# A change to a kernel

A Trainium2 kernel in raw Bass. Each change is traced through the code before it is run; then its result is given, and at the end why.

## The inputs

From the reference program:

~~~python
D_MODEL = 1024
BATCH = 1
SEQ = 1024
DEPTH = 2
CTX_LEN = 256
GRID_W = 64
N_MIXERS = 3
ROPE_BASE = 10000.0
EPS = 1e-6
BLOCK = 128
A_HEADS = 16
A_KV_HEADS = 4
A_GROUP = A_HEADS // A_KV_HEADS
A_HEAD_DIM = D_MODEL // A_HEADS
A_WIDTH = A_HEADS * A_HEAD_DIM
A_KV_WIDTH = A_KV_HEADS * A_HEAD_DIM
A_IN = 2 * A_WIDTH + 2 * A_KV_WIDTH
WINDOW = 128
B_HEADS = 16
B_NOPE = 64
B_ROPE = 32
B_V = 64
B_Q_LORA = D_MODEL // 2
B_KV_LORA = D_MODEL // 4
B_WIDTH = B_HEADS * B_V
B_IN = B_Q_LORA + B_KV_LORA + B_ROPE + B_WIDTH
C_INNER = 2 * D_MODEL
C_HEAD_DIM = 64
C_HEADS = C_INNER // C_HEAD_DIM
C_GROUPS = 4
C_HPG = C_HEADS // C_GROUPS
C_STATE = 128
C_CONV_K = 3
C_CHUNK = 128
C_CONV_DIM = C_INNER + 2 * C_GROUPS * C_STATE
C_IN = C_INNER + C_CONV_DIM + 2 * C_HEADS
DT_MIN = 1e-3
DT_MAX = 1e-1
F32 = jnp.float32
PLE_DIM = 256
RET_HEADS = 4
RET_HEAD_DIM = 128
SB_HEADS = 4
SB_HEAD_DIM = 128
RET_WIDTH = RET_HEADS * RET_HEAD_DIM
SB_WIDTH = SB_HEADS * SB_HEAD_DIM
def setup_inputs(seed=0):
    out = dict(first_inputs(seed))
    for name, value in second_inputs(seed + 1).items():
        if name != "x":
            out[name + "_2"] = value
    return out
def setup_inputs(seed=0):
    import zlib
    import numpy as np
    out = dict(_drawn_inputs(seed))
    spreads = {}
    factors = {'ctx': 3.677,
     'ada_b': 6.358,
     'norm_g': 8.0,
     'a_sink': 8.0,
     'b_q_norm': 8.0,
     'b_w_uq': 3.401,
     'b_kv_norm': 8.0,
     'rwkv_w1_2': 21.515,
     'rwkv_w2_2': 8.0,
     'rwkv_a0_2': 4.103,
     'rwkv_a1_2': 3.935,
     'rwkv_a2_2': 3.957,
     'rwkv_lnx_bias_2': 8.0}
    for name, (base, spread) in spreads.items():
        noise = np.random.default_rng([zlib.crc32(name.encode()), seed]).standard_normal(out[name].shape)
        drawn = base * np.exp(spread * noise) if base else spread * noise
        out[name] = __import__('jax').numpy.asarray(drawn.astype(out[name].dtype))
    for name, factor in factors.items():
        out[name] = (out[name] * factor).astype(out[name].dtype)
    return out
~~~

## The kernel

This version passes the check below. Parts that the changes do not touch are left out, as marked.

~~~python
import math
from contextlib import ExitStack, contextmanager
import numpy as np
import concourse.bass as bass
from concourse import mybir
from concourse.alu_op_type import AluOpType as ALU
F32 = mybir.dt.float32
ACT = mybir.ActivationFunctionType
AX = mybir.AxisListType
P = 128
D = 1024
KD = D // P
CTX_TILES, X_TILES = 2, 8
# ... lines 14 to 94 left out
    def did(self, instruction, signal=None):
# ... lines 96 to 115 left out
    def __init__(self, nc, mem, name, core, x, bank, gain, shift, rows, final=None):
        sem = lambda n: nc.alloc_semaphore(f"{name}_{n}")
        self.core, self.x, self.bank, self.gain, self.shift, self.final = core, x, bank, gain, shift, final
# ... lines 119 to 156 left out
    def __init__(self, nc, mem, name, core, gain, shift, psum, one_row=False, hT=None):
        self.gain, self.shift, self.psum = gain, shift, psum
# ... lines 159 to 209 left out
        self.psum = mem.enter_context(nc.psum_tensor("psum", [P, 8 * BANK], F32))
# ... lines 211 to 224 left out
def thin_product(pe, bank, left, right, done, second_half=None):
# ... lines 226 to 355 left out
        self.core, self.a, self.rows_out = core, a, rows_out
# ... lines 357 to 362 left out
        self.bank, self.col_bank = core.banks(0), core.banks(1)
# ... lines 364 to 422 left out
        core, part = self.core, 2 * KD
# ... lines 424 to 440 left out
def window_qkv(nc, core, a, qT, kT, v, w_q, q_in, x_in, hT, hT_dram, mask, mask_in, sink_rows, sink_in):
    name = "wq"
    NT, H, KV = ALL_TILES, A_HEADS, A_KV * A_DIM
# ... lines 444 to 595 left out
def window_attend(nc, core, a, qT, kT, v, o, mask, mask_in, sink_rows, sink_in, prefetch):
# ... lines 597 to 604 left out
    with ExitStack() as mem:
# ... lines 606 to 611 left out
        (sink_made, s_made, s_read, neg_made, p_made, pT_made, pT_moved, fifth_made, fifth_moved, pv_made, oT_moved,
         over_steps, over_made, back_read) = (nc.alloc_semaphore(f"{name}_{n}") for n in (
             "sink_made", "s_made", "s_read", "neg_made", "p_made", "pT_made", "pT_moved", "fifth_made", "fifth_moved",
             "pv_made", "oT_moved", "over_steps", "over_made", "back_read"))
# ... lines 616 to 623 left out
        with nc.Block() as block:
# ... lines 625 to 628 left out
            def _(act):
# ... lines 630 to 644 left out
                for u in range(U + BACK):
# ... lines 646 to 650 left out
                    if u >= 5 and j == 0 and w < U // 4:
# ... lines 652 to 656 left out
                        act.activation(oT[:, w % 2, :, :], o_bank.rearrange("p (j q) -> p j q", j=4), ACT.Copy).then_inc(oT_moved, 1)
            @block.vector
            def _(dve):
# ... lines 660 to 691 left out
                def normed(u):
# ... lines 693 to 695 left out
                    dve.tensor_tensor(out, fifth_bank[:, 2 * P:3 * P].rearrange("p (b d) -> p b d", b=2),
                                      fan(total[:, t % 2, 2 * p:2 * p + 2], A_DIM), ALU.mult).then_inc(back_read, 1)
# ... lines 698 to 717 left out
            def _(pe):
                def scores(u):
                    t, p = tile(u), pair(u)
                    if u:
                        pe.wait_ge(s_read, 2 * u)
                    runs, at = [], 0
                    for k in tiles(u):
                        if runs and runs[-1][0] + runs[-1][1] == k and at % BANK:
                            runs[-1][1] += 1
                        else:
                            runs.append([k, 1, at])
                        at += P
                    for k, n, at in runs:
                        for b in range(2):
                            rows = slice(b * A_DIM, (b + 1) * A_DIM)
                            last = pe.matmul(s_banks[b][:, at:at + n * P], qT[rows, p, t * P:(t + 1) * P], kT[rows, p // 4, k * P:(k + n) * P],
                                             start=True, stop=True)
                    last.then_inc(s_made, 1)
# ... lines 736 to 743 left out
                def sixth_bank(u):
                    if u >= 2:
                        pe.wait_ge(fifth_moved, sum(fifths[:u - 1]))
                    if u > BACK:
                        pe.wait_ge(back_read, u - BACK)
# ... lines 749 to 751 left out
                    if u >= BACK:
                        n = u - BACK
                        pe.wait_ge(oT_moved, n // 4 + 1)
                        last = pe.transpose(fifth_bank[:, 2 * P:3 * P], oT[:, (n // 4) % 2, n % 4, :], core.ident)
                    last.then_inc(fifth_made, 1)
                def values(u):
                    p = pair(u)
                    pe.wait_ge(pT_moved, 2 * u + 2)
                    if fifths[u]:
                        pe.wait_ge(fifth_moved, sum(fifths[:u + 1]))
                    if u >= 4 and u % 4 == 0:
                        pe.wait_ge(oT_moved, u // 4)
                    for n, k in enumerate(tiles(u)):
                        for b in range(2):
                            rows, g = slice(b * A_DIM, (b + 1) * A_DIM), (p // 4) * 2 + b
                            last = pe.matmul(o_bank[rows, (p % 4) * P:(p % 4 + 1) * P], v[:, k, g * A_DIM:(g + 1) * A_DIM], pT[:, u % 2, b, n, :],
                                             start=(n == 0), stop=(n == len(tiles(u)) - 1))
                    last.then_inc(pv_made, 1)
                for u in range(U + BACK):
                    if u < U:
                        scores(u)
# ... lines 773 to 776 left out
                    if 2 <= u <= U + 1:
                        values(u - 2)
# ... lines 779 to 872 left out
def latent_gate_and_project(nc, core, o, w_gate, w_gate_in, t1, first_in, w_later, hT, hT_dram, w_out, gate_row, final, following):
# ... lines 874 to 876 left out
    with ExitStack() as mem:
# ... lines 878 to 884 left out
        (b22_in, pair1_in, pair2_in, pair3_in, gate_in, wo_in, scaled, t1_made, t2_made, t3_made, t4_made, silu12_made, silu22_made, silu21_made,
         og11_made, og12_made, og22_made, og21_made, ogT_made, ogT_read, x11_made, x12_made, x22_made, x21_made) = (
            nc.alloc_semaphore(f"{name}_{n}") for n in (
# ... lines 888 to 897 left out
        ahead = Ahead(nc, mem, f"{name}_next", core, core.x[:, CTX_TILES, :], core.banks(4, 2), norm_columns[:, :], None, [o[:, n, :] for n in range(2)], final_gain[:, :])
        with nc.Block() as block:
            @block.sync
            def _(sp):
# ... lines 902 to 908 left out
                sp.dma_start(final_gain[:, :], final[0].partition_broadcast(P)).then_inc(ahead.constants_in, 16)
                sp.dma_start(norm_columns[:, :], columns_of(final[1]), allow_slow_non_contiguous=True).then_inc(ahead.constants_in, 16)
# ... lines 911 to 961 left out
            def _(act):
# ... lines 963 to 988 left out
                ahead.act(act, (x12_made, 1))
            @block.vector
            def _(dve):
# ... lines 992 to 1053 left out
                for j in range(PAIRS, J):
                    c11(j)
                    if j == J - 1:
                        ahead.dve_scale(dve, 2)
                        pair(j, nothing, lambda: ahead.dve_columns(dve, (seven.made4, J - 1)), nothing)
# ... lines 1059 to 1061 left out
            def _(pe):
# ... lines 1063 to 1086 left out
                for j in range(J):
# ... lines 1088 to 1098 left out
                    if j == J - 1:
                        ahead.pe_transpose(pe)
# ... lines 1101 to 1111 left out
def window_gate_and_project(nc, core, a, o, w0, w0_in, w_gate, hT, hT_dram, w_out, rows, next_gain, next_shift, following):
# ... lines 1113 to 1120 left out
    with ExitStack() as mem:
# ... lines 1122 to 1128 left out
        (b12_in, b22_in, pair1_in, pair2_in, pair3_in, pair4_in, gate_in, wo_in, wo21_in, wo12_in, t1_made, t2_made, t3_made, t4_made, silu12_made, silu22_made, silu21_made,
         og11_made, og12_made, og22_made, og21_made, ogT_made, ogT_read, times_made, x11_made, x12_made, x22_made, x21_made) = (
            nc.alloc_semaphore(f"{name}_{n}") for n in (
# ... lines 1132 to 1145 left out
        ahead = Ahead(nc, mem, f"{name}_next", core, core.x[:, CTX_TILES, :], core.banks(0, 2), next_gain, next_shift, [o[:, n, :] for n in range(2)])
        with nc.Block() as block:
# ... lines 1148 to 1236 left out
            def _(act):
# ... lines 1238 to 1266 left out
                ahead.act(act, (x12_made, NEXT_PAIR + 1))
            @block.vector
            def _(dve):
# ... lines 1270 to 1319 left out
                for j in range(J):
# ... lines 1321 to 1328 left out
                    if j == J - 1:
                        later.dve_sums(dve, CHUNKS - 1)
                        later.dve_columns(dve)
                        ahead.dve_scale(dve, 0)
# ... lines 1333 to 1346 left out
                    if j == J - 1:
                        dve.wait_ge(later.modulated, 2)
                        ahead.dve_columns(dve, (seven.made4, J - 1))
# ... lines 1350 to 1354 left out
            def _(pe):
# ... lines 1356 to 1387 left out
                for j in range(J):
# ... lines 1389 to 1402 left out
                    if j == J - 1:
                        pe.wait_ge(later.modulated, 2)
                        pe.wait_ge(later.sums_made, len(later.gates))
                        ahead.pe_transpose(pe)
# ... lines 1407 to 1422 left out
def latent_projections(nc, core, a, q_dram, qr_dram, k_dram, kr_dram, v_dram, hT, hT_dram, w_cq, w_cq_in, pair0, pair0_in):
# ... lines 1424 to 1453 left out
    with ExitStack() as mem:
# ... lines 1455 to 1475 left out
        with nc.Block() as block:
# ... lines 1477 to 1701 left out
            def _(pe):
# ... lines 1703 to 1738 left out
                def values(i):
                    at = slice((i % GROUP) * P, (i % GROUP + 1) * P)
                    for half in range(2):
                        bank = free(ring_at[("v", i, half)])
                        for k in range(VB):
                            last = pe.matmul(bank.rearrange("p (h d) -> p h d", h=H // 2), cT[:, group_of(i) % 2, QB + k, at],
                                             w_v[:, k, half * (H // 2):(half + 1) * (H // 2), :],
                                             start=(k == 0), stop=(k == VB - 1))
                        last.then_inc(ring_made, 1)
# ... lines 1748 to 1769 left out
                for s in range(STEPS + 1):
# ... lines 1771 to 1780 left out
                    if s >= 1:
# ... lines 1782 to 1784 left out
                        values(s - 1)
# ... lines 1786 to 1794 left out
def latent_attention(nc, core, q_dram, qr_dram, k_dram, kr_dram, v_dram, o, pair0, prefetch):
# ... lines 1796 to 1805 left out
    with ExitStack() as mem:
# ... lines 1807 to 1815 left out
        kr_in, s_made, top_made, neg_made, p_made, pT_made, o_made, oT_moved, back_made, inverse_made, back_read = (
            nc.alloc_semaphore(f"{name}_{n}") for n in (
                "kr_in", "s_made", "top_made", "neg_made", "p_made", "pT_made", "o_made", "oT_moved", "back_made", "inverse_made", "back_read"))
        s_banks, pT_banks, o_banks = [core.banks(n) for n in range(4)], [core.banks(4 + n) for n in range(TURNS)], [core.banks(7)[:, n * 2 * P:(n + 1) * 2 * P] for n in range(2)]
        slot = lambda g: (g // GROUPS_OF_PAIR) % 2
        tile = lambda g: 2 * (g % GROUPS_OF_PAIR)
        def operands(g):
            s = slot(g)
            if g < GROUPS_OF_PAIR:
                return tuple(pair0[n] for n in ("q", "k", "qr", "kr", "v"))
            return qT[:, s, :], kT[:, s, :], qr[:, s, :], kr[:, :], v[:, s, :, :]
        with nc.Block() as block:
            @block.sync
            def _(sp):
                values_of = v_dram.rearrange("(t p) n -> p t n", p=P)
                def load(p):
                    slot = p % 2
                    done = pair_in[slot]
                    both = lambda t: t[2 * p:2 * p + 2].rearrange("h d t -> (h d) t")
                    sp.dma_start(qT[:, slot, :], both(q_dram)).then_inc(done, 16)
                    sp.dma_start(kT[:, slot, :], both(k_dram)).then_inc(done, 16)
                    for h in range(2):
                        for i in range(2):
                            rows = slice(unit(h, i) * B_ROPE, (unit(h, i) + 1) * B_ROPE)
                            sp.dma_start(qr[rows, slot, :], qr_dram[2 * p + h]).then_inc(done, 16)
                    sp.dma_start(v[:, slot, :, :], values_of[:, :, 2 * p * B_V:(2 * p + 2) * B_V]).then_inc(done, 16)
                load(1)
                for n in range(4):
                    sp.dma_start(kr[n * B_ROPE:(n + 1) * B_ROPE, :], kr_dram).then_inc(kr_in, 16)
                load(2)
                sp.wait_ge(o_made, 2 * GROUPS_OF_PAIR)
                prefetch(sp)
                for p in range(3, PAIRS):
                    sp.wait_ge(o_made, 2 * GROUPS_OF_PAIR * (p - 1))
                    load(p)
            @block.scalar
            def _(act):
                one_table(act)
                def exp(g, j):
                    act.wait_ge(neg_made, 2 * g + j // 2 + 1)
                    act.activation(s_sb[:, g % 2, j, :], s_sb[:, g % 2, j, :], ACT.Exp, bias=negm[:, g % 2, j:j + 1],
                                   accum_out=total[:, g % 2, j:j + 1]).then_inc(p_made, 1)
                def move(g, f):
                    h, at = f // (FILLS // 2), f % (FILLS // 2)
                    act.wait_ge(pT_made, FILLS * g + f + 1)
                    if g and at == 0:
                        act.wait_ge(o_made, 2 * (g - 1) + h + 1)
                    turn = (FILLS * g + f) % TURNS
                    act.activation(pT[:, h, at * BANK:(at + 1) * BANK], pT_banks[turn], ACT.Copy).then_inc(pT_moved[turn], 1)
                exp(0, 0)
                exp(0, 1)
                for g in range(G):
                    move(g, 0)
                    move(g, 1)
                    exp(g, 2)
                    for n in range(2, 5):
                        move(g, n)
                    exp(g, 3)
                    for n in range(5, 8):
                        move(g, n)
                    if g + 1 < G:
                        exp(g + 1, 0)
                    move(g, 8)
                    move(g, 9)
                    if g + 1 < G:
                        exp(g + 1, 1)
            @block.vector
            def _(dve):
                def read_scores(g, c, j):
                    if c == 0 and g >= 2:
                        dve.wait_ge(pT_made, FILLS * (g - 1))
                    dve.wait_ge(s_made, NC * g + c + 1)
                    cols = CHUNKS[c]
                    dve.tensor_scalar(s_sb[:, g % 2, j, cols], s_banks[j][:, 0:cols.stop - cols.start], SCALE, NEG, ALU.mult, ALU.max,
                                      accum_out=smax[:, g % 2, j, c:c + 1]).then_inc(s_read[j % 2], 1)
                def maxima(g, h):
                    rows = slice(2 * h, 2 * h + 2)
                    for i in range(2):
                        dve.wait_ge(s_read[i], 2 * (NC * g + NC - 1) + h + 1)
                    dve.tensor_reduce(top[:, g % 2, rows], smax[:, g % 2, rows, :], mybir.AxisListType.X, ALU.max).then_inc(top_made, 1)
                    dve.wait_ge(top_made, 2 * g + h + 1)
                    dve.tensor_scalar(negm[:, g % 2, rows], top[:, g % 2, rows], -1.0, None, ALU.mult).then_inc(neg_made, 1)
                def evacuate(g, h):
                    dve.wait_ge(o_made, 2 * g + h + 1)
                    if g:
                        dve.wait_ge(back_made, 2 * (g - 1) + h + 1)
                    dve.tensor_copy(oT[:, h, :], o_banks[h][:, 0:P]).then_inc(oT_moved, 1)
                def normalise(g, h):
                    rows = slice(2 * h, 2 * h + 2)
                    head = 2 * (g // GROUPS_OF_PAIR) + h
                    dve.wait_ge(p_made, 4 * g + 2 * h + 2)
                    dve.reciprocal(inverse[:, g % 2, rows], total[:, g % 2, rows]).then_inc(inverse_made, 1)
                    dve.wait_ge(inverse_made, 2 * g + h + 1)
                    dve.wait_ge(back_made, 2 * g + h + 1)
# ... lines 1910 to 1927 stand in the diff
                                read_scores(g + 1, 2, unit(h, i))
                            maxima(g + 1, h)
            @block.tensor
            def _(pe):
                def scores(g, c):
                    s, cols, chunk = slot(g), CHUNKS[c], NC * g + c
                    width = cols.stop - cols.start
                    if c == 0 and g and g % GROUPS_OF_PAIR == 0:
                        pe.wait_ge(pair_in[s], LOADS * 16 * (g // (2 * GROUPS_OF_PAIR) + s))
                    q_of, k_of, qr_of, kr_of, _ = operands(g)
                    queries = lambda i: slice((tile(g) + i) * P, (tile(g) + i + 1) * P)
                    for i in range(2):
                        if chunk:
                            pe.wait_ge(s_read[i], 2 * chunk)
                        for h in range(2):
                            rows = slice(h * B_NOPE, (h + 1) * B_NOPE)
                            pe.matmul(s_banks[unit(h, i)][:, 0:width], q_of[rows, queries(i)], k_of[rows, cols], start=True, stop=False)
                    if chunk == NC * GROUPS_OF_PAIR:
                        pe.wait_ge(kr_in, 4 * 16)
                    for h in range(2):
                        for i in range(2):
                            rows = slice(unit(h, i) * B_ROPE, (unit(h, i) + 1) * B_ROPE)
                            last = pe.matmul(s_banks[unit(h, i)][:, 0:width], qr_of[rows, queries(i)], kr_of[rows, cols], start=False, stop=True)
                    last.then_inc(s_made, 1)
                def fill(g, f):
                    pe.wait_ge(p_made, 4 * g + (BLOCKS * f + BLOCKS - 1) // KT + 1)
                    turn, turned = (FILLS * g + f) % TURNS, (FILLS * g + f) // TURNS
                    if turned:
                        pe.wait_ge(pT_moved[turn], turned)
                    for n in range(BLOCKS):
                        j, t = (BLOCKS * f + n) // KT, (BLOCKS * f + n) % KT
                        last = pe.transpose(pT_banks[turn][:, n * P:(n + 1) * P], s_sb[:, g % 2, j, t * P:(t + 1) * P], core.ident)
                    last.then_inc(pT_made, 1)
# ... lines 1961 to 1968 stand in the diff
                            last = pe.matmul(o_banks[h][i * B_V:(i + 1) * B_V, 0:P], v_of[:, t, h * B_V:(h + 1) * B_V],
                                             pT[:, h, i * K + t * P:i * K + (t + 1) * P], start=(t == 0), stop=(t == KT - 1))
                    last.then_inc(o_made, 1)
                def turn_back(g, h):
                    pe.wait_ge(oT_moved, 2 * g + h + 1)
                    pe.transpose(o_banks[h][:, P:2 * P], oT[:, h, :], core.ident).then_inc(back_made, 1)
                for g in range(-1, G + 1):
# ... lines 1976 to 2000 stand in the diff
                        fill(g, 7)
                        fill(g, 8)
                        fill(g, 9)
class StickStart:
    LAST, CHUNK = 4, X_TILES // 2
    def __init__(self, nc, mem, core, o, weights):
        name, W = "sp", R_HEADS * R_DIM
        self.core, self.weights = core, weights
        self.first = mem.enter_context(nc.sbuf_tensor(f"{name}_hT", [P, KD, self.CHUNK * P], F32))[:, :, :]
        self.block = lambda t: self.first[:, :, t * P:(t + 1) * P]
        dead_x = core.x[:, 0:CTX_TILES, :].rearrange("p t (s k n) -> p (t s) k n", s=2, n=P)
        self.rows, self.turned = None, None
        self.first_p1 = o[:, 3, W:]
        self.seven = Seven(nc, mem, f"{name}_seven", [core.banks(n) for n in range(4)], [dead_x[:, n, :, :] for n in range(4)], self.sums)
        self.t2 = core.x[:, CTX_TILES + 6:CTX_TILES + 8, :].rearrange("p t (h n) -> p (t h) n", n=BANK)
        self.t1_made, self.t2_made = (nc.alloc_semaphore(f"{name}_t{n}_made") for n in (1, 2))
        self.hT_in = {t: nc.alloc_semaphore(f"{name}_hT_in{t}") for t in range(X_TILES) if t != self.LAST}
        self.w_v, self.w_g = (weights.at[f"w{n}"][:, :, :] for n in range(2))
    def sums(self, j):
        r = self.rows if j < X_TILES // 2 else self.turned
        return (r[:, j % 2, :] if j else self.first_p1), r[:, 2, :], r[:, 3, :]
    def sp_first(self, sp, hT_dram):
        sp.dma_start(self.block(0), hT_dram[0]).then_inc(self.hT_in[0], 16)
    def pool_s1_s2(self, pool, before, count):
        pool.wait_ge(self.hT_in[0], 16)
        pool.wait_ge(before.made5, count)
        self.seven.pool_s1(pool, 0, self.block(0))
        pool.wait_ge(before.made6, count)
        self.seven.pool_s2(pool, 0, self.core.hT)
    def pool_s4(self, pool, before, count):
        pool.wait_ge(before.made3, count)
        self.seven.pool_s4(pool, 0, self.core.hT)
    def pool_s3(self, pool, before, count):
        pool.wait_ge(before.made7, count)
        self.seven.pool_s3(pool, 0, self.core.hT, self.block(0))
    def act_p1(self, act):
        act.wait_ge(self.seven.made1, 1)
        act.activation(self.first_p1, self.seven.x[0], ACT.Copy).then_inc(self.seven.p1_read, 1)
    def dve_t1(self, dve):
        for n in ("w0", "w1"):
            dve.wait_ge(self.weights.arrived[n], 16)
        b12 = self.w_g[:, 0:HK, :]
        dve.tensor_tensor(b12, b12, self.w_v[:, 0:HK, :], ALU.subtract).then_inc(self.t1_made, 1)
    def dve_t2(self, dve):
        dve.wait_ge(self.t1_made, 1)
        dve.tensor_tensor(self.t2, self.w_g[:, HK:, :], self.w_g[:, 0:HK, :], ALU.subtract).then_inc(self.t2_made, 1)
    def pe_half(self, pe, k0, fresh):
        for k in (k0, k0 + 1):
            last = pe.matmul(self.seven.x[0], self.core.hT[:, k, :], self.w_v[:, k, :], start=fresh and k == k0, stop=k % HK == HK - 1, skip_group_check=True)
        return last
    def pe_1a(self, pe, before, count):
        pe.wait_ge(self.weights.arrived["w0"], 16)
        pe.wait_ge(before.c11_read, count - 1)
        self.pe_half(pe, 0, True)
    def pe_1b(self, pe):
        self.pe_half(pe, 2, False).then_inc(self.seven.made1, 1)
    def pe_2a(self, pe):
        pe.wait_ge(self.seven.p1_read, 1)
        self.pe_half(pe, HK, False)
    def pe_2b(self, pe):
        self.pe_half(pe, HK + 2, False).then_inc(self.seven.made2, 1)
    def pe_5(self, pe, before, count):
        pe.wait_ge(self.t1_made, 1)
        pe.wait_ge(before.c12_read, count)
        self.seven.pe_5(pe, 0, self.w_g[:, 0:HK, :])
def retention(nc, core, a, weights, next_weights, o, hT_dram, x_dram, stick):
    name = "ret"
    H, W, PAIRS = R_HEADS, R_HEADS * R_DIM, X_TILES // 2
    J = 2 * PAIRS
    cd = [float(np.exp(np.float32(P) * np.log(np.float32(1.0 - 2.0 ** (-5.0 - h))))) for h in range(H)]
    with ExitStack() as mem:
        sb = lambda n, shape: mem.enter_context(nc.sbuf_tensor(f"{name}_{n}", shape, F32))
        w_v, w_g, w_q, w_k = (weights.at[f"w{n}"][:, :, :] for n in range(4))
        top, low = (lambda w: w[:, 0:HK, :]), (lambda w: w[:, HK:, :])
        t2, t3, t4 = (sb(f"t{n}", [P, HK, BANK])[:, :, :] for n in (2, 3, 4))
        weights_of = lambda j: (top(w_v), low(w_v), low(w_g), top(w_g)) if j < PAIRS else (top(w_q), low(w_q), low(w_k), top(w_k))
        slots = [core.hT] + [stick.block(n) for n in range(1, 4)]
        pair_set = lambda j: [slots[2 * (j % 2) + n] for n in range(2)]
        table = sb("table", [P, X_TILES, 2, R_DIM])
        final_gain, norm_columns, gn_gain, gn_eps = sb("final_gain", [P, D]), sb("norm_columns", [P, KD]), sb("gn_gain", [P, W]), sb("gn_eps", [P, 1])
# ... lines 2081 to 2092 left out
        (norm_in, final_in, tables_in, gain_in, intra_in, final_steps, final_normed, stat_steps, xn_made, xT_made, hT_made, t1_made, t2_made, t3_made, t4_made,
         silu_made, gated, rot_steps, q_dec_made, k_dec_made, turned, moved, s_made, sT_made, kv_made, out_made, state_made, n_steps, rstd_made, o_made) = (
            nc.alloc_semaphore(f"{name}_{n}") for n in (
                "norm_in", "final_in", "tables_in", "gain_in", "intra_in", "final_steps", "final_normed", "stat_steps", "xn_made", "xT_made", "hT_made", "t1_made", "t2_made", "t3_made", "t4_made",
                "silu_made", "gated", "rot_steps", "q_dec_made", "k_dec_made", "turned", "moved", "s_made", "sT_made", "kv_made", "out_made", "state_made", "n_steps",
                "rstd_made", "o_made"))
# ... lines 2099 to 2101 left out
        bank = lambda n: heads(core.banks(n))
# ... lines 2103 to 2109 left out
        with nc.Block() as block:
# ... lines 2111 to 2146 left out
            def _(pool):
# ... lines 2148 to 2175 left out
                def times(t):
                    pool.wait_ge(n_steps, N_STEPS * (t + 1))
                    pool.tensor_tensor(gate_of(t), flat(on[t % 2]), gate_of(t), ALU.mult).then_inc(o_made, 1)
# ... lines 2179 to 2218 left out
            def _(act):
# ... lines 2220 to 2238 left out
                def values(j):
                    act.wait_ge(seven.made2, j + 1)
                    act.activation(v_of(2 * j), seven.x[j % 2], ACT.Copy).then_inc(seven.c11_read, 1)
# ... lines 2242 to 2259 left out
                values(0)
                final_norm(3)
                norm(2)
                for j in range(PAIRS):
# ... lines 2264 to 2272 left out
                    if j + 1 < PAIRS:
                        values(j + 1)
# ... lines 2275 to 2292 left out
            def _(dve):
# ... lines 2294 to 2395 left out
                def normed(t):
                    dve.wait_ge(rstd_made, t * 2 + 2)
                    if t >= 2:
                        dve.wait_ge(o_made, t - 1)
# ... lines 2400 to 2478 left out
            def _(pe):
# ... lines 2480 to 2498 left out
                def scores(t):
                    pe.wait_ge(moved, 3 * t + 2)
                    for h in range(H):
                        last = pe.matmul(s_bank[:, h, :], kT[:, h, :], qT[:, h, :], start=True, stop=True)
                    last.then_inc(s_made, 1)
# ... lines 2504 to 2532 left out
                for j in range(J):
# ... lines 2534 to 2549 left out
                    if t > 0:
                        scores(t - 1)
# ... lines 2552 to 2571 left out
                    if t >= 0:
                        scores(t)
# ... lines 2574 to 2577 left out
                scores(X_TILES - 1)
# ... lines 2579 to 2731 left out
def stick_breaking(nc, core, a, o, qT, kT, v, room, wT, prefetch, x_dram):
# ... lines 2733 to 2740 left out
    with ExitStack() as mem:
# ... lines 2742 to 2745 left out
        (mask_in, z_made, soft_steps, relu_made, summed, arg_made, w_made, turned, moved, pv_done, o_read) = (
            nc.alloc_semaphore(f"{name}_{n}") for n in (
# ... lines 2748 to 2756 left out
        with nc.Block() as block:
# ... lines 2758 to 2822 left out
            def _(pe):
                pe.wait_ge(mask_in, 16)
                def scores(u):
                    i, h = units[u]
                    if u >= 2:
                        pe.wait_ge(arg_made, u - 1)
                    queries = qT[:, h, i * P:(i + 1) * P]
                    for lo in range(0, width(u), BANK):
                        hi = min(lo + BANK, width(u))
                        pe.matmul(z(u)[:, lo:hi], queries, kT[:, h, lo:hi], start=True, stop=hi < width(u), skip_group_check=True)
                    pe.matmul(z(u)[:, i * P:], core.ident, mask[:, :], start=False, stop=True, skip_group_check=True).then_inc(z_made, 1)
# ... lines 2834 to 2853 left out
                scores(0)
                scores(1)
                for u in range(len(units)):
                    if u + 2 <= LAST:
                        scores(u + 2)
# ... lines 2859 to 2862 left out
def project_and_gate(nc, core, a, name, layer, o_row, weights, other, places, t4, p_rows, pT_all, rows=None, heads_in=None, last=None, final=None, following=None):
# ... lines 2864 to 2867 left out
    with ExitStack() as mem:
# ... lines 2869 to 2876 left out
        (p_in, o_first_in, o_rest_in, turned, turned_read, t1_made, t2_made, t3_made, t4_made, p_turned, p_moved, pp_made, pp_read,
         sig_made, out_made, x11_made, x12_made, x22_made, x21_made) = (
            nc.alloc_semaphore(f"{name}_{n}") for n in (
# ... lines 2880 to 3207 left out
        self.core, self.a, self.raw = core, a, raw
# ... lines 3209 to 3250 left out
        act.activation(self.e2, self.core.banks(4, 2), ACT.Exp, scale=-1.0).then_inc(q["L_moved"], 1)
# ... lines 3252 to 3306 left out
def rwkv_projections(nc, core, a, raw, weights, room, scan):
    name = "rp"
    LO, PAIRS, NT = LORA, X_TILES // 2, X_TILES
# ... lines 3310 to 3724 left out
class LastOutput:
    def __init__(self, nc, mem, core):
# ... lines 3727 to 3733 left out
        self.summed, self.mean_made, self.dev_made, self.dev_squared, self.var_made, self.ln_made, self.rstd_made, self.y_steps, self.y_done = (
            nc.alloc_semaphore(f"last_{n}") for n in ("summed", "mean_made", "dev_made", "dev_squared", "var_made", "ln_made", "rstd_made", "y_steps", "y_done"))
# ... lines 3736 to 3766 left out
def rwkv_scan(nc, core, a, raw, y_dram, scan, last_output, load_weights, heads_in):
    name = "rs"
    NT, H, N, PAIRS, CHUNKS = X_TILES, W_HEADS, W_DIM, W_HEADS // 2, P // W_CHUNK
# ... lines 3770 to 3773 left out
    with ExitStack() as mem:
# ... lines 3775 to 3786 left out
        U, G, HmT, S = sb("U", [P, H, N]), sb("G", [P, H, N]), sb("HmT", [P, CHUNKS, PAIRS, C]), sb("S", [P, PAIRS, N])
# ... lines 3788 to 3839 left out
        with nc.Block() as block:
# ... lines 3841 to 4112 left out
            def _(pe):
# ... lines 4114 to 4259 left out
                for i in range(NT):
                    inverse(i)
                    weigh(i)
                    ahead = i + 1 < NT
                    from_state(i, 0)
                    for n in range(0, 3):
                        turn_rows(i + 1, n) if ahead else None
                    to_state(i, 0)
                    for n in range(3, 6):
                        turn_rows(i + 1, n) if ahead else None
                    from_state(i, 1)
                    if ahead:
# ... lines 4272 to 4278 left out
                    if ahead:
# ... lines 4280 to 4283 left out
def program(nc, a, out):
    with ExitStack() as mem:
        core = Core(nc, mem)
        rows = nc.dram_tensor("modulation_rows", [2, 2, 3 * D], F32, kind="Internal").ap()
        x_tiles, ctx_tiles = (CTX_TILES, X_TILES, 0), (0, CTX_TILES, 1)
        both = ((ctx_tiles, True), (x_tiles, False))
# ... lines 4290 to 4293 left out
        both = ExitStack()
# ... lines 4295 to 4356 left out
        with ExitStack() as layer:
            o = layer.enter_context(nc.sbuf_tensor("even_o", [P, X_TILES, D], F32))
            with ExitStack() as held:
# ... lines 4360 to 4367 left out
                first = Weights(nc, held, "rwkv", {f"{name}{half}": source for n, name in enumerate("rkvg") for half, source in enumerate(halves(name, a["odd_w_in_2"][0, n]).values())},
# ... lines 4369 to 4426 left out
~~~

## The check

Each version is built for the chip and then run in the instruction-level simulator with its race detector on. The run must end, and the outputs must be finite and agree with the reference within bounds. A version can fail by a data race, a semaphore race, a deadlock, NaN or inf, wrong values, a read of memory that it has not written, or a refusal by the build. The simulator fills memory that was never written with NaN and refuses most reads of bytes that still belong to an earlier tile.

## Change 1, to the kernel above

~~~diff
--- before.py
+++ after.py
@@ -1910,18 +1910,18 @@
                     dve.tensor_tensor(o[:, tile(g):tile(g) + 2, head * B_V:(head + 1) * B_V], o_banks[h][:, P:2 * P].rearrange("q (i d) -> q i d", i=2),
                                       fan(inverse[:, g % 2, rows], B_V), ALU.mult).then_inc(back_read, 1)
                 for g in range(-1, G + 1):
-                    if g >= 1:
-                        evacuate(g - 1, 0)
-                        normalise(g - 1, 0)
                     if g + 1 < G:
                         for j in (0, 2, 1, 3):
                             read_scores(g + 1, 0, j)
                     if g >= 1:
+                        evacuate(g - 1, 0)
                         evacuate(g - 1, 1)
-                        normalise(g - 1, 1)
                     if g + 1 < G:
                         for j in (0, 2, 1, 3):
                             read_scores(g + 1, 1, j)
+                    if g >= 1:
+                        normalise(g - 1, 0)
+                        normalise(g - 1, 1)
                     if g + 1 < G:
                         for h in range(2):
                             for i in range(2):
@@ -1961,8 +1961,8 @@
                 def values(g, h):
                     for n in range(TURNS):
                         pe.wait_ge(pT_moved[n], (FILLS * g + (h + 1) * FILLS // 2 + TURNS - 1 - n) // TURNS)
-                    if 2 * g + h:
-                        pe.wait_ge(back_read, 2 * g + h)
+                    if g:
+                        pe.wait_ge(back_read, 2 * (g - 1) + h + 1)
                     v_of = operands(g)[4]
                     for t in range(KT):
                         for i in range(2):
@@ -1976,25 +1976,24 @@
                     ahead, here, behind = g + 1 < G, 0 <= g < G, g >= 1
                     if ahead:
                         scores(g + 1, 0)
-                    if behind:
-                        turn_back(g - 1, 0)
                     if here:
                         fill(g, 0)
                         fill(g, 1)
+                        fill(g, 2)
                     if behind:
+                        values(g - 1, 0)
                         values(g - 1, 1)
+                    if ahead:
+                        scores(g + 1, 1)
                     if here:
-                        fill(g, 2)
                         fill(g, 3)
                         fill(g, 4)
                     if behind:
+                        turn_back(g - 1, 0)
                         turn_back(g - 1, 1)
-                    if ahead:
-                        scores(g + 1, 1)
                     if here:
                         fill(g, 5)
                         fill(g, 6)
-                        values(g, 0)
                     if ahead:
                         scores(g + 1, 2)
                     if here:
~~~

### Trace

1. The diff, in order.
- DVE loop: `read_scores(g + 1, 0, j)` now precedes `evacuate(g - 1, 0)`. Both evacuations stand together, and both normalisations follow chunk 1. Touched: `s_sb`, `smax`, `oT`, `inverse`, bank 7.
- PE `values`: the wait `back_read >= 2g + h` becomes `back_read >= 2(g-1) + h + 1`, only if `g`.
- PE loop: `fill(g, 2)` moves up; `values(g-1, 0)` and `values(g-1, 1)` are adjacent; `scores(g+1, 1)` precedes fills 3 and 4; `turn_back(g-1, 0)` comes after fill 4, with `turn_back(g-1, 1)` directly behind it; `values(g, 0)` is gone from after fill 6.

2. Constants: the ACT loop moves fills 0 to 9, so FILLS is 10. Banks 4 to 6 hold the fills and bank 7 holds the outputs, so TURNS is 3. Four units of ten key tiles in blocks of four give the ten fills. CHUNKS indices 0, 1, 2 give NC = 3.

3. Can PE and ACT block each other? In trip g, `fill(g, 0..2)` wait for moves 7, 8, 9 of g-1, which need nothing from `values(g-1)`. `fill(g, 2)` needs `exp(g, 1)`, which ACT issues after `move(g-1, 9)`. `values(g-1, 0)` then raises `o_made` to 2(g-1)+1, which `move(g, 0)` wants. `fill(g, 3)` comes later and wants that move. `move(g, 5)` wants 2(g-1)+2, also already issued. No cycle.

4. PE and DVE: trip g=1 reads chunk 0 of group 2 after `pT_made >= 10`, met in PE trip 0. Evacuations want `o_made` 1 and 2, issued before `scores(2, 1)`. The normalisations want `back_made` 1 and 2, issued before fill 5. Then `scores(2, 2)` is issued and DVE reads it. In trip G only values, turns, evacuations and normalisations remain, and `values(G-1, h)` wants `back_read` 2(G-2)+h+1, supplied in the previous trip. Trip -1 runs scores only. The order is free of deadlock.

5. Are double buffers reused early? `exp(g+1, 0)` overwrites `total` of g-1, but its `neg_made` comes from `maxima(g+1, 0)`, after both normalisations. `maxima(g+1)` overwrites `negm` after `normalise(g-1, h)` waited for `p_made`. The early `s_sb` overwrite waits for `pT_made >= FILLS * g`, all fills of g-1, and those waited for the exponentials. These hold.

6. Loads: `load(p)` waits for `o_made >= 2 * GROUPS_OF_PAIR * (p - 1)`, every values call of pair p-2. Delayed values calls only delay that count, so `v` stays intact.

7. Bytes of the output area: `values(g, h)` overwrites `o_banks[h][:, 0:P]` after `normalise(g-1, h)`, which is behind the evacuation. `turn_back(g, h)` overwrites columns P:2P after the same normalisation. `oT[:, h, :]` is guarded by `back_made`. Start flags of half 1 come after half 0 has finished accumulating, so the sum is not broken. By bytes all is ordered.

8. Is it ordered by bank? `o_banks` is `[core.banks(7)[:, n * 2 * P:(n + 1) * 2 * P] for n in range(2)]`: both halves lie in bank 7, all 128 partitions. The PSUM page of the Trainium skill says a TensorE write and a VectorE read in one bank and quadrant at once collide even at disjoint columns, raising an error.

9. Before the change, `values(0, 1)` waited for `back_read >= 1`, so the evacuation and normalisation of half 0 were over. `values(1, 0)` waited for 2. Bank 7 passed strictly between PE and DVE.

10. After it, trip g=1: `values(0, 0)` has no `back_read` wait and raises `o_made` to 1. `values(0, 1)` also has none, since g is 0, and starts its 2 × 10 matmuls into bank 7 columns 256:384. DVE, past chunk 0, passes `o_made >= 1` and reads columns 0:128 through `tensor_copy(oT[:, 0, :], ...)`. Does anything hold PE? Its `pT_moved` waits concern group 0 moves 5 to 9, and `fill(1, 0..2)` already waited for 7, 8 and 9. ACT is in order, so nothing holds it. The write and read overlap on an ordinary schedule.

11. Similar gaps: `turn_back(g-1, 0)` needs only the first `oT_moved` while `evacuate(g-1, 1)` may read; `turn_back(g-1, 1)` can write while `normalise(g-1, 0)` reads. For middle g, `values(g, 0)` is not ordered against `normalise(g-1, 1)` by its new wait.

12. Forecast: progress and byte ownership hold, but bank 7 loses the ordering that the old `back_read` wait gave it. The first conflict expected is `values(0, 1)` against `evacuate(0, 0)`, a PSUM bank conflict. The remaining doubt is whether the detector flags disjoint columns.

Verdict before the run: it fails with a data race (chance of passing: 16 in 100).

### Result

The version failed with a data race.

~~~text
PsumBankConflict: PSUM bank conflict (core 0): DVE READ(psum) and the earlier PE WRITE(psum) both use PSUM bank 7, partitions 0-31, and nothing orders them: the earlier instruction is PE instruction #3445 and engine DVE is only synchronized with PE instructions through #3434.
Prior Instruction I-11882 :  PE Matmult out=[dt.float32@psum_set+3840:[[4096, 64], [1, 128]]] in=[dt.float32@la_pT_set+3200:[[5120, 128], [1, 128]], dt.float32@first_weights_set+3264:[[4096, 128], [1, 64]]] start_tensor_calc=False stop_tensor_calc=False tile_size=(128, 64) tile_position=(0, 0) 
Current Instruction I-10064 : DVE TensorCopy wait:S[la_o_made]>=1 out=[dt.float32@la_oT_set:[[256, 128], [1, 128]]] in=[dt.float32@psum_set+3584:[[4096, 128], [1, 128]]]  update:S[la_oT_moved]++1
~~~

## Trying a fix

Step 10 found it: `psum_set+3840` is bank 7 column 256, written by `values(0, 1)`; DVE I-10064 reads column 0 at `3584` after `la_o_made>=1`, synchronized through PE #3434, not #3445. Step 11's neighbouring gaps need the same cure: every bank-7 handover must wait for both halves.

~~~diff
--- before.py
+++ after.py
@@ -1897,5 +1897,5 @@
                     dve.tensor_scalar(negm[:, g % 2, rows], top[:, g % 2, rows], -1.0, None, ALU.mult).then_inc(neg_made, 1)
                 def evacuate(g, h):
-                    dve.wait_ge(o_made, 2 * g + h + 1)
+                    dve.wait_ge(o_made, 2 * g + 2)
                     if g:
                         dve.wait_ge(back_made, 2 * (g - 1) + h + 1)
@@ -1907,5 +1907,5 @@
                     dve.reciprocal(inverse[:, g % 2, rows], total[:, g % 2, rows]).then_inc(inverse_made, 1)
                     dve.wait_ge(inverse_made, 2 * g + h + 1)
-                    dve.wait_ge(back_made, 2 * g + h + 1)
+                    dve.wait_ge(back_made, 2 * g + 2)
                     dve.tensor_tensor(o[:, tile(g):tile(g) + 2, head * B_V:(head + 1) * B_V], o_banks[h][:, P:2 * P].rearrange("q (i d) -> q i d", i=2),
                                       fan(inverse[:, g % 2, rows], B_V), ALU.mult).then_inc(back_read, 1)
@@ -1963,5 +1963,5 @@
                         pe.wait_ge(pT_moved[n], (FILLS * g + (h + 1) * FILLS // 2 + TURNS - 1 - n) // TURNS)
                     if g:
-                        pe.wait_ge(back_read, 2 * (g - 1) + h + 1)
+                        pe.wait_ge(back_read, 2 * g)
                     v_of = operands(g)[4]
                     for t in range(KT):
@@ -1971,5 +1971,5 @@
                     last.then_inc(o_made, 1)
                 def turn_back(g, h):
-                    pe.wait_ge(oT_moved, 2 * g + h + 1)
+                    pe.wait_ge(oT_moved, 2 * g + 2)
                     pe.transpose(o_banks[h][:, P:2 * P], oT[:, h, :], core.ident).then_inc(back_made, 1)
                 for g in range(-1, G + 1):
~~~

Bank 7 now passes in four phases: both values, both evacuations, both turns, both normalisations. Each stronger count is already issued before its waiter in the new loop order: `values(g-1, 1)` precedes `scores(g+1, 1)`, and both turns precede `scores(g+1, 2)`. The new risk is a deadlock, but the order shows no cycle. A second fault hidden behind the first remains possible in `s_sb` or `inverse`, though step 5 finds the reuse guarded. Chance of passing: 90 in 100.

The patched version passed the check.

The run confirms the order of bank 7 in the simulator; the patched version was not run on a chip. The patch cures the fault, keeps the loop order and gives up the overlap of one half's copy with the other half's matmuls. "Step 11's neighbouring gaps need the same cure" is too wide: its third gap is open only at `g` = G - 1. Step 5 does not treat `inverse`, as the try has it; only DVE writes and reads that buffer, `inverse_made` stands between the write and the read, and the next group's wait on `inverse_made` stands before the buffer is written again. No run tested the other three hunks alone.

## Why change 1 failed

The deciding rule is that one PSUM bank and quadrant needs an order between a PE write and a DVE read, even at disjoint columns. Before the change, `back_read >= 2 * g + h` in `values` gave it. A chip would be harmed when the accesses overlap: the Trainium skill's PSUM page gives `PSUM_COLLISION`, status 1004 and mostly wrong data for the reader.

The trace in hindsight. The forecast before the first run was right. Step 10 decided it, and steps 8 and 9 gave the rule and the lost protection.

One part of step 11 is wrong as a listed gap: "For middle g, `values(g, 0)` is not ordered against `normalise(g-1, 1)` by its new wait." The sentence is true of that wait alone, but the pair is ordered another way: `fill(g + 1, 0)` stands before it on PE and needs `exp(g + 1, 0)`, hence `maxima(g + 1, 0)`, which DVE issues after that normalisation. Only `g` = G - 1, in trip G with no fill, lacks this.

The other two gaps in step 11 hold by the code (not run). The patched version closes them with `oT_moved` and `back_made` at `2 * g + 2`. The result settles the doubt about disjoint columns.

To carry over. When per-half waits replace a strict PE and DVE alternation, check which halves share a PSUM bank and quadrant and order every PE write against every DVE read of that bank and quadrant, whatever the columns. Include the first group, where an `if g:` guard removes the wait.
